# A change to a kernel

A Trainium2 kernel in Tile. Each change is traced through the code before it is run; then its result is given, and at the end why.

## The inputs

From the reference program:

~~~python
D_MODEL = 2048
BATCH = 1
SEQ = 256
DEPTH = 1
N_HEADS = 8
N_KV_HEADS = 2
HEAD_DIM = 128
ATTN_WIDTH = N_HEADS * HEAD_DIM
KV_WIDTH = N_KV_HEADS * HEAD_DIM
ROPE_THETA = 500000.0
ROPE_FRACTION = 4
IDX_HEADS = 16
IDX_DIM = 64
TOPK_MAX = 256
Q_BLOCK = 128
POOL_GROUPS = 4
POOL_WINDOWS = (2, 4, 8, 16)
POOL_WIDTH = D_MODEL - ATTN_WIDTH
POOL_GROUP_DIM = POOL_WIDTH // POOL_GROUPS
MIX_WIDTH = ATTN_WIDTH + POOL_WIDTH
N_EXPERT_GROUPS = 4
EXPERTS_PER_GROUP = 8
N_EXPERTS = N_EXPERT_GROUPS * EXPERTS_PER_GROUP
EXPERT_TOPK = 2
D_EXPERT = 512
NORM_EPS = 1e-6
PROJ_SPLITS = (ATTN_WIDTH, KV_WIDTH, KV_WIDTH, IDX_HEADS * IDX_DIM, IDX_DIM, IDX_HEADS, POOL_WIDTH)
PROJ_WIDTH = sum(PROJ_SPLITS)
kernel_name = "hymba_dsa_pool_hiermoe_adaln"
_drawn_inputs = setup_inputs
def setup_inputs(seed: int = 0) -> dict:
    key = jax.random.key(seed)
    ks = jax.random.split(key, 20)
    f32 = jnp.float32
    L, D = DEPTH, D_MODEL
    nrm = lambda k, shape, s: jax.random.normal(k, shape, f32) * s
    return {
        "x": nrm(ks[0], (BATCH, SEQ, D), 1.0),
        "c": nrm(ks[1], (BATCH, D), 1.0),
        "w_ada": nrm(ks[2], (L, D, 6 * D), 0.5 * D ** -0.5),
        "b_ada": nrm(ks[3], (L, 6 * D), 0.02),
        "norm1_g": 1.0 + nrm(ks[4], (L, D), 0.02),
        "w_in": nrm(ks[5], (L, D, PROJ_WIDTH), D ** -0.5),
        "q_norm_g": 1.0 + nrm(ks[6], (L, HEAD_DIM), 0.02),
        "k_norm_g": 1.0 + nrm(ks[7], (L, HEAD_DIM), 0.02),
        "w_pool": nrm(ks[8], (L, POOL_GROUPS, POOL_GROUP_DIM, POOL_GROUP_DIM), POOL_GROUP_DIM ** -0.5),
        "pool_scale": 1.0 + nrm(ks[9], (L, POOL_GROUPS, POOL_GROUP_DIM), 0.02),
        "w_out": nrm(ks[10], (L, MIX_WIDTH, D), MIX_WIDTH ** -0.5),
        "norm2_g": 1.0 + nrm(ks[11], (L, D), 0.02),
        "w_grp": nrm(ks[12], (L, D, N_EXPERT_GROUPS), D ** -0.5),
        "w_exp": nrm(ks[13], (L, D, N_EXPERTS), D ** -0.5),
        "w1": nrm(ks[14], (L, N_EXPERTS, D, D_EXPERT), D ** -0.5),
        "w3": nrm(ks[15], (L, N_EXPERTS, D, D_EXPERT), D ** -0.5),
        "w2": nrm(ks[16], (L, N_EXPERTS, D_EXPERT, D), D_EXPERT ** -0.5),
    }
def setup_inputs(seed=0):
    import zlib
    import numpy as np
    out = dict(_drawn_inputs(seed))
    spreads = {}
    factors = {'norm1_g': 6.034, 'q_norm_g': 8.0, 'k_norm_g': 8.0, 'pool_scale': 6.636, 'norm2_g': 4.154}
    for name, (base, spread) in spreads.items():
        noise = np.random.default_rng([zlib.crc32(name.encode()), seed]).standard_normal(out[name].shape)
        drawn = base * np.exp(spread * noise) if base else spread * noise
        out[name] = __import__('jax').numpy.asarray(drawn.astype(out[name].dtype))
    for name, factor in factors.items():
        out[name] = (out[name] * factor).astype(out[name].dtype)
    return out
~~~

## The kernel

This version passes the check below.

~~~python
from contextlib import ExitStack
import numpy as np
import concourse.bass as bass
import concourse.tile as tile
from concourse import mybir
from concourse._compat import with_exitstack
F32 = mybir.dt.float32
I32 = mybir.dt.int32
AF = mybir.ActivationFunctionType
ALU = mybir.AluOpType
AX = mybir.AxisListType.X
PSUM = bass.MemoryType.PSUM
P = 128
D = 2048
NT = 2
S = 256
KC = D // P
HD = 128
NH = 8
NKV = 2
IH = 16
IDD = 64
NSEL = 64
W_IDX = IH * IDD + IDD + IH
W_QKV = (NH + 2 * NKV) * HD
W_POOL = 1024
NG = 4
EPG = 8
NE = 32
DE = 512
CAP = 32
RB = 4
QE = 4
NQ = NE // QE
EPS = 1e-6
FILL = -1e30
MARK = -3e38
THRESH = -2e38
C_ID, C_TRI, C_ROPE, C_IOTA, C_DG, C_DE, C_END = 0, 128, 256, 352, 384, 388, 396
POOL_WINDOWS = (2, 4, 8, 16)
EDGE = 16
def shape_constants():
    p = np.arange(P)
    k = np.zeros((P, C_END), np.float32)
    k[:, C_ID:C_ID + P] = np.eye(P)
    k[:, C_TRI:C_TRI + P] = p[:, None] < p[None, :]
    off = C_ROPE
    for i in range(NT):
        pos = (p + i * P).astype(np.float32)
        for rd in (HD // 4, IDD // 4):
            half = rd // 2
            inv = np.float32(500000.0) ** (-(np.arange(half, dtype=np.float32) * np.float32(2.0)) / np.float32(rd))
            ang = pos[:, None] * inv[None, :].astype(np.float32)
            k[:, off:off + half] = np.cos(ang)
            k[:, off + half:off + rd] = np.sin(ang)
            off += rd
    k[:, C_IOTA:C_IOTA + CAP] = np.arange(CAP) + 1
    k[:, C_DG:C_DG + NG] = NG - np.arange(NG)
    k[:, C_DE:C_DE + EPG] = EPG - np.arange(EPG)
    band = np.zeros((P, 4, P + 2 * EDGE), np.float32)
    s = np.arange(S)[:, None]
    t = np.arange(S)[None, :]
    for g, w in enumerate(POOL_WINDOWS):
        a = np.where((s <= t) & (s > t - w), 1.0 / np.minimum(t + 1, w), 0.0) - (s == t)
        band[:, g, 0:P] = a[P:, P:]
        band[:, g, P:P + EDGE] = a[:P, :EDGE]
        band[:, g, P + EDGE:] = a[:P, P:P + EDGE]
    return k, band.reshape(P, 4 * (P + 2 * EDGE))
@with_exitstack
def layer_kernel(ctx: ExitStack, tc: tile.TileContext, x, c, w_ada, b_ada, norm1_g, w_in, q_norm_g,
                 k_norm_g, w_pool, pool_scale, w_out, norm2_g, w_grp, w_exp, w1, w3, w2,
                 kconst, kband, out):
    nc = tc.nc
    x, out = x[0], out[0]
    w_ada, b_ada, w_in, w_out = w_ada[0], b_ada[0], w_in[0], w_out[0]
    w_pool, w_grp, w_exp, w1, w3, w2 = w_pool[0], w_grp[0], w_exp[0], w1[0], w3[0], w2[0]
    one = ctx.enter_context(tc.tile_pool(name="one", bufs=1))
    wp = ctx.enter_context(tc.tile_pool(name="wp", bufs=4))
    fp = ctx.enter_context(tc.tile_pool(name="fp", bufs=3))
    rot = ctx.enter_context(tc.tile_pool(name="rot", bufs=2))
    ps1 = ctx.enter_context(tc.tile_pool(name="ps1", bufs=1, space=PSUM))
    ps2 = ctx.enter_context(tc.tile_pool(name="ps2", bufs=2, space=PSUM))
    def wtile(shape):
        return wp.tile(shape, F32, tag="w", name="w")
    FILL_SLOTS = [("f", fp)] * 3
    EARLY_SLOTS = FILL_SLOTS + [("acc", rot)] * 2
    LATE_SLOTS = FILL_SLOTS + [("Pp", one)]
    MOE_SLOTS = [(t, one) for t in ("Pq", "Pp", "H1")] + [("w", wp)] * 4 + [("H0", one)]
    FIRST_SLOTS = MOE_SLOTS + [("B8", one), ("acc", rot)] + [("f", fp)] * 3
    nslot = {}
    def slot(shape, ring):
        n = nslot.get(id(ring), 0)
        nslot[id(ring)] = n + 1
        tag, pool = ring[n % len(ring)]
        return pool.tile(shape, F32, tag=tag, name="w")
    def bank(shape, tag):
        return ps1.tile(shape, F32, tag=tag, name=tag, bufs={"mm": 2, "sm": 1, "fl": 1}[tag])
    def banks(shape):
        return ps2.tile(shape, F32, tag="b2", name="b2")
    def t2(shape=(P, 512)):
        return rot.tile(list(shape), F32, tag="t2", name="t2", bufs=4)
    def r4(shape):
        return rot.tile(shape, F32, tag="R4", name="r4", bufs=3)
    vec = one.tile([40, P], F32, name="vec")
    nc.sync.dma_start(vec[0:16], c[0].rearrange("(k p) -> k p", p=P))
    kc = one.tile([P, C_END], F32, name="kc")
    nc.sync.dma_start(kc, kconst)
    ident = kc[:, C_ID:C_ID + P]
    tri = kc[:, C_TRI:C_TRI + P]
    ones = one.tile([P, P], F32, name="ones")
    nc.vector.memset(ones, 1.0)
    neg = one.tile([P, P], F32, name="neg")
    nc.vector.tensor_scalar(neg, tri, FILL, None, op0=ALU.mult)
    xs = one.tile([P, NT, D], F32, tag="X", name="xs")
    for i in range(NT):
        nc.sync.dma_start(xs[:, i], x[i * P:(i + 1) * P])
    nc.sync.dma_start(vec[16:32], norm1_g[0].rearrange("(k p) -> k p", p=P))
    nc.sync.dma_start(vec[32:40], pool_scale[0].rearrange("g (k p) -> (g k) p", p=P))
    bvec = one.tile([32, P], F32, name="bvec")
    nc.sync.dma_start(bvec, b_ada[0:2 * D].rearrange("(k p) -> k p", p=P))
    cs = one.tile([16, P], F32, name="cs")
    nc.scalar.activation(cs, vec[0:16], AF.Silu)
    pt = bank([P, 256], "sm")
    nc.tensor.transpose(pt[:, 0:16], cs, ident[0:16, 0:16])
    sT = one.tile([P, KC], F32, name="sT")
    nc.vector.tensor_copy(sT, pt[:, 0:16])
    def ada_pieces(sec, c0, width, acc, ring):
        nk = 2048 // width
        def piece(q):
            w = slot([P, nk, width], ring)
            nc.sync.dma_start(
                w, w_ada[q * nk * P:(q + 1) * nk * P, sec * D + c0:sec * D + c0 + width].rearrange("(k p) n -> p k n", p=P))
            for kk in range(nk):
                k = q * nk + kk
                if k == 0:
                    nc.vector.tensor_scalar(acc, w[:, kk], sT[:, 0:1], None, op0=ALU.mult)
                else:
                    nc.vector.scalar_tensor_tensor(acc, w[:, kk], sT[:, k:k + 1], acc, op0=ALU.mult, op1=ALU.add)
        return [lambda q=q: piece(q) for q in range(KC // nk)]
    s1T = one.tile([P, KC], F32, name="s1T")
    sh1T = one.tile([P, KC], F32, name="sh1T")
    BLOCKS = [(0, 2), (2, 2), (4, 4), (8, 4), (12, 4)]
    bacc = one.tile([P, 2, 2, 512], F32, tag="B8", name="bacc")
    def block_ada(b):
        k0, nk = BLOCKS[b]
        acc = bacc[:, b % 2]
        width = nk * P
        ring = EARLY_SLOTS if b < 2 else FILL_SLOTS
        return ada_pieces(1, k0 * P, width, acc[:, 1, 0:width], ring) + ada_pieces(0, k0 * P, width, acc[:, 0, 0:width], ring)
    def block_scales(b):
        k0, nk = BLOCKS[b]
        acc = bacc[:, b % 2]
        pt = bank([P, 2, nk], "sm")
        for sec in (1, 0):
            for j in range(nk):
                nc.tensor.matmul(pt[:, sec, j:j + 1], lhsT=acc[:, sec, j * P:(j + 1) * P], rhs=ones[:, 0:1],
                                 start=True, stop=True)
        sl = slice(k0, k0 + nk)
        nc.vector.scalar_tensor_tensor(s1T[:, sl], pt[:, 1], 1.0, b1T[:, 16 + k0:16 + k0 + nk], op0=ALU.add, op1=ALU.add)
        nc.vector.tensor_mul(s1T[:, sl], s1T[:, sl], g1T[:, sl])
        nc.vector.tensor_add(sh1T[:, sl], pt[:, 0], b1T[:, k0:k0 + nk])
    pt = bank([P, 256], "sm")
    nc.tensor.transpose(pt[:, 0:40], vec, ident[0:40, 0:40])
    nc.tensor.transpose(pt[:, 64:96], bvec, ident[0:32, 0:32])
    vT = one.tile([P, 96], F32, name="vT")
    nc.vector.tensor_copy(vT[:, 0:40], pt[:, 0:40])
    nc.vector.tensor_copy(vT[:, 64:96], pt[:, 64:96])
    g1T, plT, b1T = vT[:, 16:32], vT[:, 32:40], vT[:, 64:96]
    vb2 = one.tile([12, 512], F32, name="vb2")
    nc.sync.dma_start(vb2[0:4], norm2_g[0].rearrange("(k n) -> k n", n=512))
    nc.sync.dma_start(vb2[4:12], b_ada[3 * D:5 * D].rearrange("(k n) -> k n", n=512))
    pt = bank([P, RB, 12], "sm")
    for r in range(RB):
        nc.tensor.transpose(pt[:, r], vb2.rearrange("k (q r) -> k r q", r=RB)[:, r], ident[0:12, 0:12])
    v2T = one.tile([P, 12, RB], F32, name="v2T")
    nc.vector.tensor_copy(v2T, pt.rearrange("p r k -> p k r"))
    def rms(ss, n, name):
        r = one.tile([P, ss.shape[1]], F32, name=name)
        nc.vector.tensor_scalar(r, ss, 1.0 / n, EPS, op0=ALU.mult, op1=ALU.add)
        nc.scalar.activation(r, r, AF.Sqrt)
        nc.vector.reciprocal(r, r)
        return r
    xn = one.tile([P, NT, D], F32, tag="N", name="xn")
    ss1 = one.tile([P, NT], F32, name="ss1")
    for i in range(NT):
        nc.scalar.activation(xn[:, i], xs[:, i], AF.Square, accum_out=ss1[:, i:i + 1])
        rs1 = rms(ss1[:, i:i + 1], D, f"rs1{i}")
        nc.scalar.activation(xn[:, i], xs[:, i], AF.Copy, scale=rs1)
    for piece in block_ada(0):
        piece()
    results = {}
    def gate_end(sec, acc, name):
        gt = one.tile([P, D], F32, tag="gate", name=name)
        for n in range(4):
            brow = t2([1, 512])
            nc.sync.dma_start(brow, b_ada[sec * D + n * 512:sec * D + (n + 1) * 512].unsqueeze(0))
            pt = bank([P, 512], "fl")
            nc.tensor.matmul(pt, lhsT=ones, rhs=acc[:, n * 512:(n + 1) * 512], start=True, stop=False)
            nc.tensor.matmul(pt, lhsT=ones[0:1], rhs=brow, start=False, stop=True)
            nc.scalar.copy(gt[:, n * 512:(n + 1) * 512], pt)
        results[name] = gt
    def vec_end(acc, bias, gain, name):
        av = acc.rearrange("p (k q r) -> p k r q", q=P, r=RB)
        pt = bank([P, KC], "fl")
        for k in range(KC):
            nc.tensor.matmul(pt[:, k:k + 1], lhsT=av[:, k // RB, k % RB], rhs=ones[:, 0:1], start=True, stop=True)
        v = one.tile([P, KC], F32, name=name)
        if gain is None:
            nc.vector.tensor_add(v, pt, bias)
        else:
            nc.vector.scalar_tensor_tensor(v, pt, 1.0, bias, op0=ALU.add, op1=ALU.add)
            nc.vector.tensor_mul(v, v, gain)
        results[name] = v
    fill_ring = list(FILL_SLOTS)
    def fill_steps():
        v2 = lambda j: v2T[:, 4 * j:4 * j + 4].rearrange("p k r -> p (k r)")
        for name, sec in (("gt1", 2), ("sc2T", 4), ("sh2T", 3), ("gt2", 5)):
            acc = rot.tile([P, D], F32, tag="acc", name="acc")
            yield from ada_pieces(sec, 0, D, acc, fill_ring)
            if sec == 5:
                results["gt2 sums"] = acc
            elif sec == 2:
                yield lambda: gate_end(sec, acc, name)
            elif sec == 4:
                yield lambda: vec_end(acc, v2(2), v2(0), name)
            else:
                yield lambda: vec_end(acc, v2(1), None, name)
    steps = fill_steps()
    def fill(n):
        for _ in range(n):
            step = next(steps, None)
            if step is not None:
                step()
    def rope(v, heads, half, i, off):
        cosb = kc[:, C_ROPE + i * 48 + off:C_ROPE + i * 48 + off + half][:, None, :].to_broadcast([P, heads, half])
        sinb = kc[:, C_ROPE + i * 48 + off + half:C_ROPE + i * 48 + off + 2 * half][:, None, :].to_broadcast([P, heads, half])
        a, bb = v[:, :, 0:half], v[:, :, half:2 * half]
        t = r4([P, 4, 17 * 8]) if heads * half <= 17 * 8 else r4([P, 4, 160])
        tv = [t[:, j, 0:heads * half].rearrange("p (h d) -> p h d", d=half) for j in range(4)]
        nc.vector.tensor_mul(tv[0], a, cosb)
        nc.vector.tensor_mul(tv[1], bb, sinb)
        nc.vector.tensor_mul(tv[2], bb, cosb)
        nc.vector.tensor_mul(tv[3], a, sinb)
        nc.vector.tensor_sub(a, tv[0], tv[1])
        nc.vector.tensor_add(bb, tv[2], tv[3])
    NPR = IH // 2
    NHK = NH + NKV
    sels = []
    def indexer():
        qiT = one.tile([P, NPR, S], F32, tag="B8", name="qiT")
        kiT = one.tile([P, S], F32, name="kiT")
        wis = one.tile([P, NT, IH], F32, name="wis")
        for i in range(NT):
            rope(pidx[:, i, 0:17 * IDD].rearrange("p (h d) -> p h d", d=IDD), 17, 8, i, 32)
            kid = t2([P, 2, IDD])
            nc.vector.tensor_copy(kid, pidx[:, i, 1024:1088][:, None, :].to_broadcast([P, 2, IDD]))
            nc.vector.tensor_scalar(wis[:, i], pidx[:, i, 1088:1104], 1.0 / 32.0, None, op0=ALU.mult)
            pk = bank([P, P], "sm")
            nc.tensor.transpose(pk, kid.rearrange("p a d -> p (a d)"), ident)
            nc.vector.tensor_copy(kiT[:, i * P:(i + 1) * P], pk)
            pt = banks([P, NPR, P])
            for pr in range(NPR):
                nc.tensor.transpose(pt[:, pr], pidx[:, i, pr * P:(pr + 1) * P], ident)
            nc.scalar.copy(qiT[:, :, i * P:(i + 1) * P], pt)
        for i in range(NT):
            n = P * (i + 1)
            score = rot.tile([P, S], F32, tag="score", name="score")
            sc = score[:, 0:n]
            for pp in range(NPR // 2):
                pl = banks([P, 2, 2, S])
                for u in range(2):
                    pr = pp * 2 + u
                    for hf in range(2):
                        nc.tensor.matmul(pl[:, hf, u, 0:n], lhsT=qiT[hf * 64:(hf + 1) * 64, pr, i * P:(i + 1) * P],
                                         rhs=kiT[hf * 64:(hf + 1) * 64, 0:n], start=True, stop=True)
                rl = r4([P, 2, 2, S])
                for hf in range(2):
                    nc.scalar.activation(rl[:, hf, :, 0:n], pl[:, hf, :, 0:n], AF.Relu)
                for u in range(2):
                    for hf in range(2):
                        h = (pp * 2 + u) * 2 + hf
                        if h == 0:
                            nc.vector.tensor_scalar(sc, rl[:, hf, u, 0:n], wis[:, i, 0:1], None, op0=ALU.mult)
                        else:
                            nc.vector.scalar_tensor_tensor(sc, rl[:, hf, u, 0:n], wis[:, i, h:h + 1], sc, op0=ALU.mult, op1=ALU.add)
            nc.vector.tensor_add(score[:, i * P:n], score[:, i * P:n], neg)
            m8 = rot.tile([P, 8], F32, tag="m8", name="m8")
            for r in range(NSEL // 8):
                nc.vector.max(out=m8, in_=sc)
                nc.vector.match_replace(out=sc, in_to_replace=m8, in_values=sc, imm_value=MARK)
            nc.vector.tensor_scalar(sc, sc, THRESH, FILL, op0=ALU.is_gt, op1=ALU.mult)
            nc.vector.tensor_tensor(score[:, i * P:n], score[:, i * P:n], neg, op=ALU.min)
            sels.append(score)
    qkT = {}
    def norm_qk():
        qkg = one.tile([P, 2, HD], F32, name="qkg")
        nc.sync.dma_start(qkg[:, 0], q_norm_g.to_broadcast([P, HD]))
        nc.sync.dma_start(qkg[:, 1], k_norm_g.to_broadcast([P, HD]))
        qT = one.tile([P, NH, S], F32, tag="Pi", name="qT")
        kT = one.tile([P, NKV, S], F32, name="kT")
        for i in range(NT):
            qk = pqkv[:, i, 0:NHK * HD]
            ssq = one.tile([P, NHK], F32, name=f"ssq{i}")
            sq = r4([P, HD])
            for h in range(NHK):
                nc.scalar.activation(sq, qk[:, h * HD:(h + 1) * HD], AF.Square, accum_out=ssq[:, h:h + 1])
            rq = rms(ssq, HD, f"rq{i}")
            for h in range(NHK):
                v = pqkv[:, i, h * HD:(h + 1) * HD]
                nc.vector.scalar_tensor_tensor(v, v, rq[:, h:h + 1], qkg[:, 0 if h < NH else 1], op0=ALU.mult, op1=ALU.mult)
            rope(qk.rearrange("p (h d) -> p h d", d=HD), NHK, 16, i, 0)
            pt = banks([P, NH, P])
            for h in range(NH):
                nc.tensor.transpose(pt[:, h], pqkv[:, i, h * HD:(h + 1) * HD], ident)
            nc.scalar.copy(qT[:, :, i * P:(i + 1) * P], pt)
            pk = bank([P, NKV, P], "sm")
            for g in range(NKV):
                nc.tensor.transpose(pk[:, g], pqkv[:, i, (NH + g) * HD:(NH + g + 1) * HD], ident)
            nc.scalar.copy(kT[:, :, i * P:(i + 1) * P], pk)
        qkT["q"], qkT["k"] = qT, kT
    hTs = [one.tile([P, KC // 2, S], F32, tag=f"H{h}", name="hT") for h in range(2)]
    pidx = one.tile([P, NT, W_IDX], F32, tag="Pi", name="pidx")
    pqkv = one.tile([P, NT, W_QKV], F32, tag="Pq", name="pqkv")
    ppool = one.tile([P, NT, W_POOL], F32, tag="Pp", name="ppool")
    parts = []
    for t, base, width in ((pidx, W_QKV, W_IDX), (pqkv, 0, W_QKV), (ppool, W_QKV + W_IDX, W_POOL)):
        for c0 in range(0, width, 512):
            parts.append((t, base + c0, c0, min(512, width - c0)))
    for b, (k0, nk) in enumerate(BLOCKS):
        block_scales(b)
        pt = banks([P, 4, S])
        for j in range(nk):
            for i in range(NT):
                nc.tensor.transpose(pt[:, j, i * P:(i + 1) * P], xn[:, i, (k0 + j) * P:(k0 + j + 1) * P], ident)
        for j in range(nk):
            k = k0 + j
            nc.scalar.activation(hTs[k // 8][:, k % 8], pt[:, j], AF.Identity, scale=s1T[:, k:k + 1], bias=sh1T[:, k:k + 1])
        nxt = block_ada(b + 1) if b + 1 < len(BLOCKS) else []
        for pi, (dst, wc, c0, width) in enumerate(parts):
            w = wtile([P, nk, width])
            nc.sync.dma_start(w, w_in[k0 * P:(k0 + nk) * P, wc:wc + width].rearrange("(k p) n -> p k n", p=P))
            for i in range(NT):
                po = bank([P, 512], "mm")
                for j in range(nk):
                    k = k0 + j
                    nc.tensor.matmul(po[:, :width], lhsT=hTs[k // 8][:, k % 8, i * P:(i + 1) * P], rhs=w[:, j],
                                     start=(j == 0), stop=(j == nk - 1))
                d = dst[:, i, c0:c0 + width]
                if b == 0:
                    nc.scalar.copy(d, po[:, :width])
                else:
                    nc.vector.tensor_add(d, d, po[:, :width])
            if nxt:
                nxt.pop(0)()
            if b == 2 and pi % 4 == 3:
                fill(1)
            if b == 3 and pi % 2 == 1:
                fill(1)
            if b == 4:
                fill(2 if pi < 4 else 1)
                if pi == 2:
                    indexer()
                if pi == 5:
                    norm_qk()
    mixA = one.tile([P, KC // 2, S], F32, tag="H0", name="mixA")
    spare = one.tile([P, 2, 2048], F32, tag="N", name="spare")
    REP = NH // NKV
    scale = HD ** -0.5
    qT, kT = qkT["q"], qkT["k"]
    def probs(i, g):
        n = P * (i + 1)
        pl = banks([P, REP, S])
        for r in range(REP):
            nc.tensor.matmul(pl[:, r, 0:n], lhsT=qT[:, g * REP + r, i * P:(i + 1) * P], rhs=kT[:, g, 0:n],
                             start=True, stop=True)
        lg = r4([P, REP, S])
        nc.vector.scalar_tensor_tensor(lg[:, :, 0:n], pl[:, :, 0:n], scale,
                                       sels[i][:, 0:n][:, None, :].to_broadcast([P, REP, n]), op0=ALU.mult, op1=ALU.add)
        mx = rot.tile([P, REP], F32, tag="mx", name="mx")
        nc.vector.reduce_max(mx, lg[:, :, 0:n], axis=AX)
        nc.vector.tensor_scalar(mx, mx, -1.0, None, op0=ALU.mult)
        sm = rot.tile([P, REP], F32, tag="sm", name="sm")
        for r in range(REP):
            nc.scalar.activation(lg[:, r, 0:n], lg[:, r, 0:n], AF.Exp, bias=mx[:, r:r + 1], accum_out=sm[:, r:r + 1])
        nc.vector.reciprocal(sm, sm)
        for r in range(REP):
            nc.scalar.activation(lg[:, r, 0:n], lg[:, r, 0:n], AF.Copy, scale=sm[:, r:r + 1])
        return lg
    def weigh(i, g, lg):
        pT = spare[:, 1, g * 1024:(g + 1) * 1024].rearrange("p (s r t) -> p s r t", s=NT, r=REP)
        pb = banks([P, NT, REP, P])
        for st in range(i + 1):
            for r in range(REP):
                nc.tensor.transpose(pb[:, st, r], lg[:, r, st * P:(st + 1) * P], ident)
        nc.scalar.copy(pT[:, 0:i + 1], pb[:, 0:i + 1])
        po = bank([P, REP, P], "sm")
        for st in range(i + 1):
            nc.tensor.matmul(po, lhsT=pqkv[:, st, (NHK + g) * HD:(NHK + g + 1) * HD], rhs=pT[:, st],
                             start=(st == 0), stop=(st == i))
        nc.scalar.copy(mixA[:, g * REP:(g + 1) * REP, i * P:(i + 1) * P], po)
    pend = []
    for i in range(NT):
        for g in range(NKV):
            pend.append((i, g, probs(i, g)))
            if len(pend) > 2:
                weigh(*pend.pop(0))
    for args in pend:
        weigh(*args)
    band = wtile([P, 4, P + 2 * EDGE])
    nc.sync.dma_start(band, kband.rearrange("p (g t) -> p g t", g=4))
    wpl = wtile([P, NG, 2, 256])
    nc.sync.dma_start(wpl, w_pool.rearrange("g (k p) d -> p g k d", p=P))
    mixP = one.tile([P, KC // 2, S], F32, tag="H1", name="mixP")
    mxd = spare[:, 0].rearrange("p (c t) -> p c t", c=8)
    for g in range(NG):
        pm = bank([P, 2, S], "mm")
        for u in range(2):
            cc = g * 2 + u
            lo, hi = ppool[:, 0, cc * P:(cc + 1) * P], ppool[:, 1, cc * P:(cc + 1) * P]
            nc.tensor.matmul(pm[:, u, 0:EDGE], lhsT=lo, rhs=band[:, g, P:P + EDGE], start=True, stop=True)
            nc.tensor.matmul(pm[:, u, EDGE:P], lhsT=lo, rhs=band[:, g, EDGE:P], start=True, stop=True)
            nc.tensor.matmul(pm[:, u, P:S], lhsT=hi, rhs=band[:, g, 0:P], start=True, stop=False)
            nc.tensor.matmul(pm[:, u, P:P + EDGE], lhsT=lo, rhs=band[:, g, P + EDGE:], start=False, stop=True)
        nc.scalar.copy(mxd[:, g * 2:(g + 1) * 2], pm)
    for g in range(NG):
        py = bank([P, 2, S], "mm")
        for dd in range(2):
            for k in range(2):
                nc.tensor.matmul(py[:, dd], lhsT=wpl[:, g, k, dd * P:(dd + 1) * P], rhs=mxd[:, g * 2 + k],
                                 start=(k == 0), stop=(k == 1))
        for dd in range(2):
            j = g * 2 + dd
            nc.scalar.activation(mixP[:, j], py[:, dd], AF.Copy, scale=plT[:, j:j + 1])
    def out_proj(mix, k0, label, after=None):
        for n in range(4):
            ws = []
            for q in range(2):
                w = wtile([P, 4, 512])
                r0 = (k0 + q * 4) * P
                nc.sync.dma_start(w, w_out[r0:r0 + 512, n * 512:(n + 1) * 512].rearrange("(k p) n -> p k n", p=P))
                ws.append(w)
            for i in range(NT):
                po = bank([P, 512], "mm")
                for k in range(8):
                    nc.tensor.matmul(po, lhsT=mix[:, k, i * P:(i + 1) * P], rhs=ws[k // 4][:, k % 4],
                                     start=(k == 0), stop=(k == 7))
                xv = xs[:, i, n * 512:(n + 1) * 512]
                t = t2()
                nc.vector.tensor_mul(t, po, results["gt1"][:, n * 512:(n + 1) * 512])
                nc.vector.tensor_add(xv, xv, t)
            if after is not None:
                after(n)
            fill(3)
    wr = one.tile([P, KC // RB, RB, 36], F32, name="wr")
    for k in range(KC // RB):
        nc.sync.dma_start(wr[:, k, :, 0:NE], w_exp.rearrange("(k p r) e -> k p r e", p=P, r=RB)[k])
        nc.sync.dma_start(wr[:, k, :, NE:36], w_grp.rearrange("(k p r) e -> k p r e", p=P, r=RB)[k])
    out_proj(mixP, 8, "wo_pool")
    fill(14)
    fill_ring[:] = LATE_SLOTS
    sc2T = results["sc2T"]
    ss2 = one.tile([P, NT, 4], F32, name="ss2")
    lr = one.tile([P, NT, 36], F32, name="lr")
    brt = one.tile([P, 36], F32, name="brt")
    x1c = one.tile([P, NT, KC // RB, RB, P], F32, tag="N", name="x1c")
    def route_block(n):
        if n == 3:
            while "sh2T" not in results:
                fill(1)
            sh2T = results["sh2T"]
            pb = bank([P, 36], "sm")
            for k in range(KC):
                nc.tensor.matmul(pb, lhsT=sh2T[:, k:k + 1].to_broadcast([P, P]), rhs=wr[:, k // RB, k % RB],
                                 start=(k == 0), stop=(k == KC - 1))
            nc.vector.tensor_copy(brt, pb)
        for i in range(NT):
            t = t2()
            nc.scalar.activation(t, xs[:, i, n * 512:(n + 1) * 512], AF.Square, accum_out=ss2[:, i, n:n + 1])
        xv = xs[:, :, n * 512:(n + 1) * 512].rearrange("p i (q r) -> p i r q", q=P, r=RB)
        for i in range(NT):
            nc.scalar.copy(x1c[:, i, n], xv[:, i])
        pt = banks([P, 4, S])
        for u in range(4):
            for i in range(NT):
                nc.tensor.transpose(pt[:, u, i * P:(i + 1) * P], xv[:, i, u], ident)
        h = r4([P, 4, S])
        for u in range(4):
            k = n * 4 + u
            if u % 2:
                nc.vector.tensor_scalar(h[:, u], pt[:, u], sc2T[:, k:k + 1], None, op0=ALU.mult)
            else:
                nc.scalar.activation(h[:, u], pt[:, u], AF.Copy, scale=sc2T[:, k:k + 1])
        pl = bank([P, NT, 36], "sm")
        for i in range(NT):
            for u in range(4):
                k = n * 4 + u
                nc.tensor.matmul(pl[:, i], lhsT=h[:, u, i * P:(i + 1) * P], rhs=wr[:, k // RB, k % RB],
                                 start=(u == 0), stop=(u == 3))
        if n == 0:
            nc.vector.tensor_copy(lr, pl)
        else:
            nc.vector.tensor_add(lr, lr, pl)
    out_proj(mixA, 0, "wo_attn", route_block)
    ssr = one.tile([P, NT], F32, name="ssr")
    nc.vector.reduce_sum(ssr, ss2, axis=AX)
    rs2 = rms(ssr, D, "rs2")
    for i in range(NT):
        nc.vector.scalar_tensor_tensor(lr[:, i], lr[:, i], rs2[:, i:i + 1], brt, op0=ALU.mult, op1=ALU.add)
    def small(name, *shape):
        return one.tile([P, NT, *shape], F32, name=name)
    def bc(ap, *shape):
        return ap.to_broadcast([P, NT, *shape])
    def first_of(src, top, n, desc, name):
        o, u = small(name + "o", n), small(name + "u", 1)
        nc.vector.tensor_tensor(o, src, bc(top, n), op=ALU.is_equal)
        nc.vector.tensor_mul(o, o, bc(desc[:, None, :], n))
        nc.vector.reduce_max(u, o, axis=AX)
        nc.vector.tensor_tensor(o, o, bc(u, n), op=ALU.is_equal)
        return o
    def softmax(src, n, name):
        m, e, r = small(name + "m", 1), small(name + "e", n), small(name + "r", 1)
        nc.vector.reduce_max(m, src, axis=AX)
        nc.vector.tensor_sub(e, src, bc(m, n))
        nc.scalar.activation(e, e, AF.Exp)
        nc.vector.reduce_sum(r, e, axis=AX)
        nc.vector.reciprocal(r, r)
        nc.vector.tensor_mul(e, e, bc(r, n))
        return e
    dg, de = kc[:, C_DG:C_DG + NG], kc[:, C_DE:C_DE + EPG]
    pg = softmax(lr[:, :, NE:36], NG, "pg")
    p_g = small("p_g", 1)
    nc.vector.reduce_max(p_g, pg, axis=AX)
    gone = first_of(pg, p_g, NG, dg, "fg")
    gb = bc(gone[:, :, :, None], NG, EPG)
    els = small("els", NG, EPG)
    nc.vector.tensor_mul(els, lr[:, :, 0:NE].rearrange("p i (g e) -> p i g e", g=NG), gb)
    el = small("el", EPG)
    nc.vector.reduce_sum(el, els.rearrange("p i g e -> p i e g"), axis=AX)
    pe = softmax(el, EPG, "pe")
    m1, m2 = small("m1", 1), small("m2", 1)
    nc.vector.reduce_max(m1, pe, axis=AX)
    o1 = first_of(pe, m1, EPG, de, "f1")
    pe2 = small("pe2", EPG)
    nc.vector.scalar_tensor_tensor(pe2, o1, -4.0, pe, op0=ALU.mult, op1=ALU.add)
    nc.vector.reduce_max(m2, pe2, axis=AX)
    o2 = first_of(pe2, m2, EPG, de, "f2")
    mem8, mem = small("mem8", EPG), small("mem", NG, EPG)
    nc.vector.tensor_add(mem8, o1, o2)
    nc.vector.tensor_mul(mem, bc(mem8[:, :, None, :], NG, EPG), gb)
    memf = mem.rearrange("p i g e -> p i (g e)")
    pr = bank([P, 3, NE], "sm")
    nc.tensor.matmul(pr[:, 0], lhsT=tri, rhs=memf[:, 0], start=True, stop=True)
    nc.tensor.matmul(pr[:, 1], lhsT=ones, rhs=memf[:, 0], start=True, stop=False)
    nc.tensor.matmul(pr[:, 1], lhsT=tri, rhs=memf[:, 1], start=False, stop=True)
    nc.tensor.matmul(pr[:, 2], lhsT=ones, rhs=memf[:, 0], start=True, stop=False)
    nc.tensor.matmul(pr[:, 2], lhsT=ones, rhs=memf[:, 1], start=False, stop=True)
    pos = small("pos", NE)
    nc.vector.scalar_tensor_tensor(pos, pr[:, 0:2], 1.0, memf, op0=ALU.add, op1=ALU.mult)
    ws, c8, t8 = small("ws", 1), small("c8", EPG), small("t8", EPG)
    nc.vector.tensor_add(ws, m1, m2)
    nc.vector.reciprocal(ws, ws)
    nc.vector.tensor_mul(ws, ws, p_g)
    nc.vector.tensor_mul(m1, m1, ws)
    nc.vector.tensor_mul(m2, m2, ws)
    nc.vector.tensor_mul(c8, o1, bc(m1, EPG))
    nc.vector.tensor_mul(t8, o2, bc(m2, EPG))
    nc.vector.tensor_add(c8, c8, t8)
    cmb = small("cmb", NG, EPG)
    nc.vector.tensor_mul(cmb, bc(c8[:, :, None, :], NG, EPG), gb)
    cmb = cmb.rearrange("p i g e -> p i (g e)")
    over = small("over", NE)
    nc.vector.scalar_tensor_tensor(over, pr[:, 0:2], float(CAP), cmb, op0=ALU.is_ge, op1=ALU.mult)
    most = one.tile([P, 1], F32, name="most")
    nc.vector.reduce_max(most, pr[:, 2], axis=AX)
    mosti = one.tile([P, 1], I32, name="mosti")
    nc.vector.tensor_copy(mosti, most)
    first = list(FIRST_SLOTS)
    sh2T = results["sh2T"]
    def moe_w(shape):
        if first:
            return slot(shape, [first.pop(0)])
        return slot(shape, MOE_SLOTS)
    iota = kc[:, C_IOTA:C_IOTA + CAP]
    QS = QE * CAP
    def gather(e0):
        gq = rot.tile([P, NT, QE, CAP], F32, tag="gq", name="gq")
        gw = t2([P, NT, QE, CAP])
        nc.vector.tensor_tensor(gq, bc(iota[:, None, None, :], QE, CAP), bc(pos[:, :, e0:e0 + QE, None], QE, CAP), op=ALU.is_equal)
        nc.vector.tensor_mul(gw, gq, bc(cmb[:, :, e0:e0 + QE, None], QE, CAP))
        for i in range(NT):
            nc.vector.tensor_scalar(gq[:, i], gq[:, i], rs2[:, i:i + 1], None, op0=ALU.mult)
        xg = one.tile([P, KC, QS], F32, tag="B8" if e0 // QE % 2 else "Pi", name="xg")
        for kq in range(2):
            px = banks([P, 8, QS])
            for u in range(8):
                k = kq * 8 + u
                for i in range(NT):
                    nc.tensor.matmul(px[:, u], lhsT=x1c[:, i, k // RB, k % RB],
                                     rhs=gq[:, i].rearrange("p e s -> p (e s)"), start=(i == 0), stop=(i == NT - 1))
            for u in range(8):
                k = kq * 8 + u
                nc.vector.tensor_scalar(xg[:, k], px[:, u], sc2T[:, k:k + 1], sh2T[:, k:k + 1], op0=ALU.mult, op1=ALU.add)
        pt = bank([P, NT, P], "sm")
        for i in range(NT):
            nc.tensor.transpose(pt[:, i], gw[:, i].rearrange("p e s -> p (e s)"), ident)
        gwT = rot.tile([P, NT, P], F32, tag="gwT", name="gwT")
        nc.vector.tensor_copy(gwT, pt)
        return xg, gwT
    def hidden(e0, xg):
        hs = [bank([P, DE], "mm") for _ in range(2)]
        for kb in range(KC // RB):
            for wx, h in ((w1, hs[0]), (w3, hs[1])):
                ws = []
                for e in range(QE):
                    w = moe_w([P, RB, DE])
                    nc.sync.dma_start(w, wx[e0 + e, kb * RB * P:(kb + 1) * RB * P, :].rearrange("(p r) n -> p r n", r=RB))
                    ws.append(w)
                for r in range(RB):
                    k = kb * RB + r
                    for e in range(QE):
                        nc.tensor.matmul(h[e * CAP:(e + 1) * CAP, :], lhsT=xg[:, k, e * CAP:(e + 1) * CAP], rhs=ws[e][:, r],
                                         start=(k == 0), stop=(k == KC - 1), skip_group_check=True,
                                         tile_position=(0, e * CAP))
        a = t2()
        nc.scalar.activation(a, hs[0], AF.Silu)
        nc.vector.tensor_mul(a, a, hs[1])
        return a
    def turned(a):
        pa = bank([P, 4, P], "sm")
        for f in range(4):
            nc.tensor.transpose(pa[:, f], a[:, f * P:(f + 1) * P], ident)
        aT = t2([P, 4, P])
        nc.vector.tensor_copy(aT, pa)
        return aT
    def combine(py, c0, m, gwT, store):
        gt2 = results["gt2"]
        y = t2()
        nc.vector.tensor_mul(y[:, 0:m], py, gt2[:, c0:c0 + m])
        for i in range(NT):
            pz = bank([P, 512], "mm")
            nc.tensor.matmul(pz[:, 0:m], lhsT=gwT[:, i], rhs=y[:, 0:m], start=True, stop=True)
            xv = xs[:, i, c0:c0 + m]
            nc.vector.tensor_add(xv, xv, pz[:, 0:m])
        if store:
            nc.scalar.dma_start(out[:, c0:c0 + m].rearrange("(i p) n -> p i n", p=P), xs[:, :, c0:c0 + m])
    def down(e0, aT, gwT):
        py = [banks([P, 1024]) for _ in range(2)]
        for f in range(4):
            ws = []
            for e in range(QE):
                w = moe_w([P, D])
                nc.sync.dma_start(w, w2[e0 + e, f * P:(f + 1) * P, :])
                ws.append(w)
            for n in range(4):
                for e in range(QE):
                    nc.tensor.matmul(py[n // 2][e * CAP:(e + 1) * CAP, (n % 2) * 512:(n % 2 + 1) * 512],
                                     lhsT=aT[:, f, e * CAP:(e + 1) * CAP], rhs=ws[e][:, n * 512:(n + 1) * 512],
                                     start=(f == 0), stop=(f == 3), skip_group_check=True,
                                     tile_position=(0, e * CAP))
        for n in range(4):
            combine(py[n // 2][:, (n % 2) * 512:(n % 2 + 1) * 512], n * 512, 512, gwT, False)
    def down_last(e0, aT, gwT):
        for c0, width in ((0, 1024), (1024, 512), (1536, 256), (1792, 256)):
            py = banks([P, width])
            for f in range(4):
                ws = []
                ne = min(QE, 2048 // width)
                for e in range(0, QE, ne):
                    w = moe_w([P, ne, width])
                    nc.sync.dma_start(w, w2[e0 + e:e0 + e + ne, f * P:(f + 1) * P, c0:c0 + width].rearrange("e p n -> p e n"))
                    ws += [w[:, u] for u in range(ne)]
                for n in range(0, width, 512):
                    nw = slice(n, min(n + 512, width))
                    for e in range(QE):
                        nc.tensor.matmul(py[e * CAP:(e + 1) * CAP, nw], lhsT=aT[:, f, e * CAP:(e + 1) * CAP],
                                         rhs=ws[e][:, nw], start=(f == 0), stop=(f == 3), skip_group_check=True,
                                         tile_position=(0, e * CAP))
            for n in range(0, width, 512):
                m = min(512, width)
                combine(py[:, n:n + m], c0 + n, m, gwT, True)
    def overflow():
        gt2 = results["gt2"]
        h2 = []
        for hf in range(2):
            h2T = slot([P, 8, S], FILL_SLOTS)
            x1n = wtile([P, NT, 8, P])
            for i in range(NT):
                nc.vector.tensor_scalar(x1n[:, i], x1c[:, i, hf * 2:hf * 2 + 2].rearrange("p k r q -> p (k r) q"), rs2[:, i:i + 1], None, op0=ALU.mult)
            for kq in range(2):
                pt = banks([P, 4, S])
                for u in range(4):
                    for i in range(NT):
                        nc.tensor.transpose(pt[:, u, i * P:(i + 1) * P], x1n[:, i, kq * 4 + u], ident)
                for u in range(4):
                    k = hf * 8 + kq * 4 + u
                    nc.scalar.activation(h2T[:, kq * 4 + u], pt[:, u], AF.Identity, scale=sc2T[:, k:k + 1], bias=sh2T[:, k:k + 1])
            h2.append(h2T)
        with tc.For_i(0, NE, 1) as ev:
            cw = rot.tile([P, NT], F32, tag="cw", name="cw")
            for i in range(NT):
                nc.vector.tensor_copy(cw[:, i:i + 1], over[:, i, bass.ds(ev, 1)])
            at = r4([P, 4, S])
            for i in range(NT):
                hs = [bank([P, DE], "mm") for _ in range(2)]
                for wx, h in ((w1, hs[0]), (w3, hs[1])):
                    for kq in range(4):
                        w = wtile([P, RB, DE])
                        nc.sync.dma_start(w, wx[bass.ds(ev, 1), kq * 512:(kq + 1) * 512, :].rearrange("o (p r) n -> p (o r) n", r=RB))
                        for u in range(4):
                            k = kq * 4 + u
                            nc.tensor.matmul(h, lhsT=h2[k // 8][:, k % 8, i * P:(i + 1) * P], rhs=w[:, u],
                                             start=(k == 0), stop=(k == KC - 1))
                a = t2()
                nc.scalar.activation(a, hs[0], AF.Silu)
                nc.vector.tensor_mul(a, a, hs[1])
                pa = bank([P, 4, P], "sm")
                for f in range(4):
                    nc.tensor.transpose(pa[:, f], a[:, f * P:(f + 1) * P], ident)
                nc.vector.tensor_copy(at[:, :, i * P:(i + 1) * P], pa)
            for n in range(4):
                w = wtile([P, 4, 512])
                nc.sync.dma_start(w, w2[bass.ds(ev, 1), :, n * 512:(n + 1) * 512].rearrange("o (k p) n -> p (o k) n", p=P))
                for i in range(NT):
                    py = bank([P, 512], "sm")
                    for f in range(4):
                        nc.tensor.matmul(py, lhsT=at[:, f, i * P:(i + 1) * P], rhs=w[:, f], start=(f == 0), stop=(f == 3))
                    y = t2()
                    nc.vector.scalar_tensor_tensor(y, py, cw[:, i:i + 1], gt2[:, n * 512:(n + 1) * 512], op0=ALU.mult, op1=ALU.mult)
                    xv = xs[:, i, n * 512:(n + 1) * 512]
                    nc.vector.tensor_add(xv, xv, y)
    xg, gwT = gather(0)
    fill(100)
    for q in range(NQ):
        a = hidden(q * QE, xg)
        if q == 0:
            gate_end(5, results["gt2 sums"], "gt2")
        held = gwT
        if q + 1 < NQ:
            xg, gwT = gather((q + 1) * QE)
            down(q * QE, turned(a), held)
        else:
            down_last(q * QE, turned(a), held)
    rv = nc.values_load(mosti[0:1, 0:1], min_val=0, max_val=S)
    with tc.If(rv > CAP):
        overflow()
        for i in range(NT):
            nc.sync.dma_start(out[i * P:(i + 1) * P], xs[:, i])
_INS = ['x', 'c', 'w_ada', 'b_ada', 'norm1_g', 'w_in', 'q_norm_g', 'k_norm_g', 'w_pool', 'pool_scale',
        'w_out', 'norm2_g', 'w_grp', 'w_exp', 'w1', 'w3', 'w2']
_OUTS = [((1, 256, 2048), 'float32')]
def kernel(**inputs):
    import numpy as _np
    import concourse.bacc as _bacc
    import concourse.tile as _tile
    from concourse import mybir as _mybir
    from concourse.bass_utils import run_bass_kernel_spmd as _run
    nc = _bacc.Bacc("TRN2", target_bir_lowering=False, num_devices=1)
    arrays, args = {}, []
    consts = shape_constants()
    for name, a in [(n, _np.ascontiguousarray(inputs[n])) for n in _INS] + [("kconst", consts[0]), ("kband", consts[1])]:
        arrays[f"in_{name}_dram"] = a
        args.append(nc.dram_tensor(f"in_{name}_dram", a.shape, _mybir.dt.from_np(a.dtype), kind="ExternalInput").ap())
    for i, (shape, dtype) in enumerate(_OUTS):
        dt = _mybir.dt.from_np(_np.dtype(dtype))
        args.append(nc.dram_tensor(f"out_{i}_dram", shape, dt, kind="ExternalOutput").ap())
    with _tile.TileContext(nc, schedule_with_timeline_sim=True) as tc:
        layer_kernel(tc, *args)
    r = _run(nc, [arrays], core_ids=[0])
    got = tuple(r.results[0][f"out_{i}_dram"] for i in range(len(_OUTS)))
    return got[0]
~~~

## The check

Each version is built for the chip and then run in the instruction-level simulator with its race detector on. The run must end, and the outputs must be finite and agree with the reference within bounds. A version can fail by a data race, a semaphore race, a deadlock, NaN or inf, wrong values, a read of memory that it has not written, or a refusal by the build. The simulator fills memory that was never written with NaN and refuses most reads of bytes that still belong to an earlier tile. Tile gives a tile its slot at its first write; tiles of one tag take their slots in the order in which the code first writes them, while other ready work may be reordered; a deadlock over slots is found when the kernel is built.

## Change 1, to the kernel above

~~~diff
--- before.py
+++ after.py
@@ -85,8 +85,8 @@
     FILL_SLOTS = [("f", fp)] * 3
     EARLY_SLOTS = FILL_SLOTS + [("acc", rot)] * 2
     LATE_SLOTS = FILL_SLOTS + [("Pp", one)]
-    MOE_SLOTS = [(t, one) for t in ("Pq", "Pp", "H1")] + [("w", wp)] * 4 + [("H0", one)]
-    FIRST_SLOTS = MOE_SLOTS + [("B8", one), ("acc", rot)] + [("f", fp)] * 3
+    MOE_SLOTS = [(t, one) for t in ("Pq", "Pp", "H1")] + [("w", wp)] * 4 + [("H0", one)] + [("f", fp)] * 3 + [("acc", rot)] * 2
+    FIRST_SLOTS = MOE_SLOTS[:8] + [("B8", one), ("acc", rot)] + [("f", fp)] * 3
     nslot = {}
     def slot(shape, ring):
         n = nslot.get(id(ring), 0)
~~~

### Trace

1. The diff has one hunk, two lines. `MOE_SLOTS` grows from 8 entries to 13: after `("H0", one)` come three `("f", fp)` and two `("acc", rot)`. `FIRST_SLOTS` now starts from `MOE_SLOTS[:8]`, so it stays Pq, Pp, H1, w×4, H0, B8, acc, f×3. The users are `moe_w` in `hidden`, `down` and `down_last`. No shape, PSUM bank or index changes.

2. Space: does any tag grow? The expert tiles are [P,4,512], [P,2048] or [P,ne,width] with ne*width at most 2048, so 8192 bytes per partition. Tag `f` already holds [P,nk,width] of 2048 elements, and `acc` is [P,D], also 8192 bytes. Both tags already carried such tiles through `FIRST_SLOTS`. Nothing grows.

3. Ring counters: `slot(shape, [first.pop(0)])` uses a list of length one, so n % 1 = 0. `MOE_SLOTS` keeps its own id and starts at n = 0 once `first` is empty. `first` yields tiles 0 to 12 of the expert stream; tile 13 takes `MOE_SLOTS[0]`.

4. `hidden(0)` by hand: 4 kb × 2 weights × 4 experts = 32 tiles.
 - kb 0: tiles 0-7 (Pq, Pp, H1, w, w, w, w, H0).
 - kb 1: tiles 8-15; tile 8 is B8, tile 9 is acc, 10-12 are f, 13-15 are Pq, Pp, H1.
 - kb 2: tiles 16-23; 16-19 are w, 20 is H0, 21-23 are f.
 - kb 3: w1 takes tiles 24-27, with ring indices 11, 12, 0, 1: acc, acc, Pq, Pp.
 Tiles 24 and 25 are therefore both `acc`, in one group of four.

5. Who else holds `acc`? `rot` has bufs=2. `fill_steps` does `results["gt2 sums"] = acc` for sec 5, and this is read only by `gate_end(5, results["gt2 sums"], "gt2")`, called after `hidden(0, xg)`. That tile holds one slot throughout `hidden(0)`. Tile 9 takes the other, the one of the sh2T sums, and is freed after its kb 1 matmuls.

6. Does a slot rotate strictly, so that tile 24 itself needs the sums' slot? Tag `t2` (4 bufs) answers. At q = 0, `a` is live while four `brow` tiles are written, and `a` is read only in `turned(a)`, behind `gather(4)`, whose `gw` is a later `t2` tile. Strict rotation would block the passing code there. Slots come from whichever is free, so tile 24 gets tile 9's slot. That narrower suspicion closes.

7. Can tile 25 get a slot? At that point `acc` is held by the gt2 sums and tile 24. Tile 24 is released after its last read, the matmul at r = 3, e = 0. The code order is `for r in range(RB)` outside `for e in range(QE)`: r=0 e=0 reads tile 24, r=0 e=1 reads `ws[1]` = tile 25, then r=1 e=0 reads tile 24 again. Tile 24's release stands behind a matmul that needs tile 25's DMA, which needs a slot.

8. Could `gate_end(5)` run early and free the sums? Its `brow` is a `t2` tile, first written after `a = t2()` in `hidden(0)`. `a` is written from `hs[0]`, whose group stops at k = 15 in kb 3, using tiles 24-27. First writes of one tag keep code order, so brow cannot precede `a`. Each side waits for the other.

9. Could the matmuls of e = 0 for r = 1..3 move ahead of r=0 e=1? They write disjoint partitions, h[0:32] against h[32:64], of one bank in one tile `h`. Tracking there is by bank, and two TensorE instructions on one bank are kept in queue order. That holds r=1 e=0 behind r=0 e=1, so the cycle stands. Only a scheduler without this edge could drain tile 24 first; this is the remaining doubt.

10. The three added `f` entries: fill's `f` tiles are finished by `fill(100)`, and bufs=3 covers indices 8-10. Later groups can hold two `acc` tiles, but the sums are then released, so two slots suffice. `overflow` uses `FILL_SLOTS` after the loop; its tiles come later in tag order and wait normally.

11. Weighing: data and space show no fault; ordering on reused slots is tracked by Tile. The one fault is three simultaneously live `acc` tiles (gt2 sums, 24, 25) in two slots, met in kb 3 of `hidden(0)` while scheduling. The forecast is a deadlock over slots, found when the kernel is built.

Verdict before the run: it deadlocks (chance of passing: 10 in 100).

### Result

The version deadlocked.

~~~text
DeadlockException: Deadlock detected!
Tile fl_2434 (needed by I-2435, InstMatmult from kernel.py::198) is waiting for a slot of tag 'fl' (without tag= or offset=, a tile's tag is its name) of pool 'ps1' (bufs=1); all of that tag's slots are held by fl_2428.
Tile gq_3242 (needed by I-3244, InstTensorTensor from kernel.py::588) is waiting for a slot of tag 'gq' (without tag= or offset=, a tile's tag is its name) of pool 'rot' (bufs=2); all of that tag's slots are held by gq_2450, gq_2846.
Tile w_2376 (needed by I-2377, InstDMACopy from kernel.py::616) is waiting for a slot of tag 'acc' of pool 'rot' (bufs=2); all of that tag's slots are held by acc_1954, w_2374.
Tile w_2551 (needed by I-2552, InstDMACopy from kernel.py::652) is waiting for a slot of tag 'Pq' of pool 'one' (bufs=1); all of that tag's slots are held by w_2378.
Tile w_2569 (needed by I-2570, InstDMACopy from kernel.py::652) is waiting for a slot of tag 'Pp' of pool 'one' (bufs=1); all of that tag's slots are held by w_2380.
Tile w_2597 (needed by I-2598, InstDMACopy from kernel.py::652) is waiting for a slot of tag 'H0' of pool 'one' (bufs=1); all of that tag's slots are held by w_2523.
Tile w_2599 (needed by I-2600, InstDMACopy from kernel.py::652) is waiting for a slot of tag 'f' of pool 'fp' (bufs=3); all of that tag's slots are held by w_2525, w_2527, w_2545.
Tile w_2595 (needed by I-2596, InstDMACopy from kernel.py::652) is waiting for a slot of tag 'w' (without tag= or offset=, a tile's tag is its name) of pool 'wp' (bufs=4); all of that tag's slots are held by w_2521, w_2573, w_2575, w_2593.
Tile w_2679 (needed by I-2680, InstDMACopy from kernel.py::616) is waiting for a slot of tag 'H1' of pool 'one' (bufs=1); all of that tag's slots are held by w_2571.
If the tiles on a line above must be live at the same time, raise bufs= for their tag or give some of them another tag.
  line 766, in kernel: with _tile.TileContext(nc, schedule_with_timeline_sim=True) as tc:
~~~

## Trying a fix

Steps 5 to 9 found this. On the `acc` line, `acc_1954` is the gt2 sums, `w_2374` is tile 24 and the waiting `w_2376` is tile 25. The adjacent `acc` entries in `MOE_SLOTS` set it off; each group of four may hold only one.

~~~diff
--- before.py
+++ after.py
@@ -86,5 +86,5 @@
     EARLY_SLOTS = FILL_SLOTS + [("acc", rot)] * 2
     LATE_SLOTS = FILL_SLOTS + [("Pp", one)]
-    MOE_SLOTS = [(t, one) for t in ("Pq", "Pp", "H1")] + [("w", wp)] * 4 + [("H0", one)] + [("f", fp)] * 3 + [("acc", rot)] * 2
+    MOE_SLOTS = [(t, one) for t in ("Pq", "Pp", "H1")] + [("w", wp)] * 4 + [("H0", one), ("acc", rot)] + [("f", fp)] * 3 + [("acc", rot)]
     FIRST_SLOTS = MOE_SLOTS[:8] + [("B8", one), ("acc", rot)] + [("f", fp)] * 3
     nslot = {}
~~~

The `acc` entries now stand at ring indices 8 and 12, so `hidden(0)` meets them at tiles 21 and 25, in different groups. Tile 21 can finish before tile 25 needs its slot, while the sums keep the other. All 13 entries and `MOE_SLOTS[:8]` stay, and no tile grows. Any four consecutive entries hold at most one `acc`, four `w` and three `f`. What remains is a second slot cycle hidden by the first, which seems unlikely. Chance of passing: 90 in 100.

The patched version passed the check.

The pass confirms that spacing the two `acc` entries cures the deadlock with all 13 entries kept; the patched version was not run on a chip. It gives up no entry, but until the sums are released tile 25 must wait for tile 21's slot. The cause's "each group of four may hold only one" is true only while the gt2 sums hold a slot; afterwards two slots serve two `acc` tiles, as step 10 says.

## Why change 1 failed

The case turns on one rule, from how Tile gives out slots: tiles of one tag that must be live together, counting any older tile whose release waits for them, may not exceed bufs. Before the change the only `acc` entry in the expert stream was the one in `FIRST_SLOTS`, tile 9. It shared the two slots with the sums, and its last matmul needed no further `acc` tile.

On a chip. The build stops while the instructions are being ordered, so no program exists and nothing reaches a chip.

The trace in hindsight. The forecast was right, and steps 4 to 8 decided it. Step 6 has one false phrase, "`a` is read only in `turned(a)`": `nc.vector.tensor_mul(a, a, hs[1])` in `hidden` also reads it, which leaves its argument intact. Step 9's doubt is settled: the build found the deadlock, so no e = 0 matmul overtook the waiting e = 1 matmul to free tile 24. Step 10's clearing of the three `f` entries agrees with the patched version, which keeps them.

To carry over. When a rotating list of tile tags gains entries, number the tiles and, for every group whose members are live together, count its uses of each tag, adding any longer-lived tile of that tag whose release must wait for the group. Compare that sum with bufs.
